# A change to a kernel

A Trainium2 kernel in raw Bass. Each change is traced through the code before it is run; then its result is given, and at the end why.

## The inputs

From the reference program:

~~~python
D_MODEL = 1024
BATCH = 1
SEQ = 1024
DEPTH = 1
DEC_BATCH = 1
DEC_SEQ = 256
PAST_LEN = 128
ATTN_WIDTH = D_MODEL // 2
RWKV_WIDTH = D_MODEL - ATTN_WIDTH
ATTN_HEADS = 4
ATTN_QK_DIM = ATTN_WIDTH // (2 * ATTN_HEADS)
ATTN_V_DIM = 2 * ATTN_QK_DIM
RWKV_HEAD = 64
RWKV_HEADS = RWKV_WIDTH // RWKV_HEAD
DECAY_LORA = 32
AAA_LORA = 32
GATE_LORA = 96
ATTN_COLS = 3 * ATTN_WIDTH
RWKV_COLS = 3 * RWKV_WIDTH + 2 * DECAY_LORA + 2 * AAA_LORA + GATE_LORA
IN_COLS = ATTN_COLS + RWKV_COLS
RWKV_SPLITS = tuple(int(s) for s in np.cumsum([RWKV_WIDTH] * 3 + [DECAY_LORA] * 2 + [AAA_LORA] * 2 + [GATE_LORA])[:-1])
N_EXPERTS = 16
EXPERT_FF = 2 * D_MODEL
CAPACITY_FACTOR = 2
Q_BLOCK = 128
NORM_EPS = 1e-6
GN_EPS = 64e-5
kernel_name = 'hybrid_diffattn_rwkv7_ec_encoder'
_drawn_inputs = setup_inputs
def setup_inputs(seed: int = 0) -> dict:
    key = jax.random.key(seed)
    ks = jax.random.split(key, 32)
    nrm = lambda i, shape, s: jax.random.normal(ks[i], shape, jnp.float32) * s
    L = DEPTH
    return {
        'x_prompt': nrm(0, (BATCH, SEQ, D_MODEL), 1.0),
        'x_sample': nrm(1, (DEC_BATCH, DEC_SEQ, D_MODEL), 1.0),
        'norm1_g': 1.0 + nrm(2, (L, D_MODEL), 0.02),
        'w_in': nrm(3, (L, D_MODEL, IN_COLS), D_MODEL ** -0.5),
        'lambda_qk': nrm(4, (L, 4, ATTN_QK_DIM), 0.1),
        'subln_g': 1.0 + nrm(5, (L, ATTN_V_DIM), 0.02),
        'shift_mu': jax.random.uniform(ks[6], (L, 2, RWKV_COLS), jnp.float32, 0.0, 0.5),
        'w0': jax.random.uniform(ks[7], (L, 2, RWKV_WIDTH), jnp.float32, -6.0, -0.5),
        'w2': nrm(8, (L, 2, DECAY_LORA, RWKV_WIDTH), 0.1 * DECAY_LORA ** -0.5),
        'a0': nrm(9, (L, 2, RWKV_WIDTH), 0.1),
        'a2': nrm(10, (L, 2, AAA_LORA, RWKV_WIDTH), 0.1 * AAA_LORA ** -0.5),
        'g2': nrm(11, (L, GATE_LORA, RWKV_WIDTH), GATE_LORA ** -0.5),
        'k_k': 0.85 + nrm(12, (L, RWKV_WIDTH), 0.02),
        'k_a': 1.0 + nrm(13, (L, RWKV_WIDTH), 0.02),
        'r_k': nrm(14, (L, RWKV_HEADS, RWKV_HEAD), 0.1),
        'lnx_w': 1.0 + nrm(15, (L, RWKV_WIDTH), 0.02),
        'lnx_b': nrm(16, (L, RWKV_WIDTH), 0.02),
        'w_out': nrm(17, (L, D_MODEL, D_MODEL), D_MODEL ** -0.5),
        'norm2_g': 1.0 + nrm(18, (L, D_MODEL), 0.02),
        'w_router': nrm(19, (L, D_MODEL, N_EXPERTS), D_MODEL ** -0.5),
        'w_gate': nrm(20, (L, N_EXPERTS, D_MODEL, EXPERT_FF), D_MODEL ** -0.5),
        'w_up': nrm(21, (L, N_EXPERTS, D_MODEL, EXPERT_FF), D_MODEL ** -0.5),
        'w_down': nrm(22, (L, N_EXPERTS, EXPERT_FF, D_MODEL), EXPERT_FF ** -0.5),
        'final_g': 1.0 + nrm(23, (D_MODEL,), 0.02),
    }
def setup_inputs(seed=0):
    import zlib
    import numpy as np
    out = dict(_drawn_inputs(seed))
    spreads = {}
    factors = {'lambda_qk': 5.417,
     'subln_g': 3.793,
     'w2': 8.0,
     'a0': 3.12,
     'a2': 3.612,
     'k_k': 5.205,
     'k_a': 4.886,
     'lnx_w': 4.621,
     'lnx_b': 7.245,
     'norm2_g': 4.31,
     'final_g': 2.903}
    for name, (base, spread) in spreads.items():
        noise = np.random.default_rng([zlib.crc32(name.encode()), seed]).standard_normal(out[name].shape)
        drawn = base * np.exp(spread * noise) if base else spread * noise
        out[name] = __import__('jax').numpy.asarray(drawn.astype(out[name].dtype))
    for name, factor in factors.items():
        out[name] = (out[name] * factor).astype(out[name].dtype)
    return out
~~~

## The kernel

This version passes the check below. Parts that the changes do not touch are left out, as marked.

~~~python
import math
from contextlib import ExitStack
import concourse.bass as bass
from concourse import mybir
import numpy as np
P = 128
D = 1024
KD = D // P
T0, T1 = 1024, 256
NT = T0 + T1
NTT = NT // P
HEADS_A = 4
AW = 512
RW = 512
RT = RW // P
LORA = 128
GATE = 96
IN_COLS = 3 * AW + 3 * RW + LORA + GATE
ZT = 3 * RT + 2
C = 64
NE = 16
# ... lines 22 to 28 left out
CHUNKS = ((0, 512), (512, 512), (1024, 256))
F_R, F_K, F_V, F_KK, F_SIG, F_IC, F_BONUS, F_GATE = 0, 4, 8, 12, 16, 24, 32, 36
N_FEAT = 40
P_MU = 0
P_W0 = P_MU + 2 * ZT
P_A0 = P_W0 + 2 * RT
P_KK = P_A0 + 2 * RT
P_KA = P_KK + RT
P_RK = P_KA + RT
P_LW = P_RK + RT
P_LB = P_LW + RT
N_PAR = P_LB + RT
BIAS_W = T0 + T0 - P
def build(nc, tokens, gains, sub_g, w_in, lam_qk, par, w2, a2, g2, w_out, w_router,
# ... lines 43 to 49 left out
    feat = nc.dram_tensor("feat", (N_FEAT, P, NT), F32).ap()
    resid = nc.dram_tensor("resid", (NT, D), F32).ap()
    h2 = nc.dram_tensor("h2", (NT, D), F32).ap()
    with ExitStack() as ctx:
        def sb(name, shape, dt=F32):
            return ctx.enter_context(nc.sbuf_tensor(name, shape, dt))
        ident = sb("ident", [P, P])
        onesbd = sb("onesbd", [P, P])
# ... lines 58 to 60 left out
        pars = sb("pars", [P, N_PAR])
        muc = sb("muc", [P, ZT])
        cst = sb("cst", [P, 4])
# ... lines 64 to 69 left out
        def at(off, *dims):
            n = int(np.prod(dims))
            v = arena[:, off:off + n]
            if len(dims) == 1:
                return v
            if len(dims) == 2:
                return v.rearrange("p (a b) -> p a b", b=dims[1])
            if len(dims) == 3:
                return v.rearrange("p (a b c) -> p a b c", b=dims[1], c=dims[2])
            return v.rearrange("p (a b c d) -> p a b c d", b=dims[1], c=dims[2], d=dims[3])
        F16 = mybir.dt.float16
        W_SCALE = 256.0
        Q_SCALE = 0.125
        PRODUCTS = ((0, 0), (0, 1), (1, 0))
        A_, B_, C_, D_ = 0, 10240, 20480, 25600
        E_ = D_ + ZT * NT
        hT2 = at(A_, KD * NT).bitcast(F16).rearrange("p (w k n) -> p w k n", w=2, k=KD)
        qk = at(B_, KD, NT)
        vt = at(C_, NTT, AW)
        zt = at(D_, ZT, NT)
        wraw = [at(B_ + (KD - 2 + b) * NT, KD * P) for b in range(2)]
# ... lines 91 to 97 stand in the diff
        g1 = at(D_ + 5 * D, D)
        wv = at(D_ + 8 * D, KD * AW)
        wv2 = at(D_ + 8 * D + KD * AW, KD * AW).bitcast(F16).rearrange("p (w m) -> p w m", w=2)
        assert D_ + 8 * D + 2 * KD * AW <= E_
        ps = ctx.enter_context(nc.psum_tensor("ps", [P, 8 * 512], F32))
        carry = sb("carry", [P, 4])
        def bank(b, n=512):
            return ps[:, b * 512:b * 512 + n]
        sems = {}
        def sem(name):
            sems[name] = ctx.enter_context(nc.semaphore(name))
            return sems[name]
        consts_in = sem("consts_in")
        tables_in = sem("tables_in")
        eps_ready = sem("eps_ready")
        x_in = [sem(f"x_in{b}") for b in range(2)]
# ... lines 114 to 130 left out
        with nc.Block() as block:
            @block.sync
            def _(sp):
                sp.dma_start(ident[:, :], c_mask[:, 0:P]).then_inc(consts_in, 16)
                sp.dma_start(g1, gains[0:1, :].partition_broadcast(P)).then_inc(consts_in, 16)
                for b in range(2):
                    sp.dma_start(xt[:, b], tokens[b * P:(b + 1) * P, :]).then_inc(x_in[b], 16)
                sp.dma_start(pars[:, :], par).then_inc(consts_in, 16)
                sp.dma_start(wv.rearrange("p (k n) -> p k n", n=AW), w_in[:, 2 * AW:3 * AW].rearrange("(k p) n -> p k n", p=P)).then_inc(wv_in, 16)
                with sp.Fori(1, NTT // 2) as j:
                    for b in range(2):
                        sp.wait_ge(x_free[b], j)
                        sp.dma_start(xt[:, b], tokens[ds((2 * j + b) * P, P), :]).then_inc(x_in[b], 16)
# ... lines 144 to 146 left out
                sp.dma_start(onesbd[:, :], c_mask[:, P:2 * P]).then_inc(tables_in, 16)
                sp.dma_start(subg[:, :], sub_g.partition_broadcast(P)).then_inc(tables_in, 16)
                sp.dma_start(causal[:, :, :].rearrange("p a b -> p (a b)"),
                             c_mask[:, 2 * P:2 * P + 4 * C]).then_inc(tables_in, 16)
                sp.dma_start(lvl[:, :, :, :].rearrange("p a b c -> p (a b c)"),
                             c_mask[:, 2 * P + 4 * C:2 * P + (4 + 2 * len(LEVELS)) * C]).then_inc(tables_in, 16)
                sp.dma_start(lamr[:, 0:256], lam_qk.partition_broadcast(P)).then_inc(tables_in, 16)
# ... lines 154 to 174 left out
            def _(act):
                act.wait_ge(eps_ready, 1)
                def pair(j):
                    for b in range(2):
# ... lines 179 to 181 left out
                        act.activation(small[:, 2 + b:3 + b], small[:, b:b + 1], ACT.Sqrt,
                                       bias=cst[:, 0:1], scale=1.0 / D).then_inc(rms_ready, 1)
# ... lines 184 to 195 left out
                def weights_hi(n, b):
                    act.wait_ge(w_in_in[b], 16 * n + 16)
                    act.activation(wb2[:, b, 0], wraw[b], ACT.Copy, scale=W_SCALE).then_inc(w_in_hi, 1)
# ... lines 199 to 216 left out
                def keep_qk(j, b, more):
# ... lines 218 to 220 left out
                    act.activation(qk[:, 2 * j + b, :], ps[:, b * 2048:b * 2048 + NT], ACT.Copy,
                                   scale=(Q_SCALE if 2 * j + b < HEADS_A else 1.0) / W_SCALE).then_inc(proj_out, 1)
# ... lines 223 to 226 left out
            def _(v):
# ... lines 228 to 253 left out
                def weights_lo(j, b):
                    v.wait_ge(w_in_hi, 2 * j + b + 2)
                    v.scalar_tensor_tensor(wb2[:, b, 1], wraw[b], W_SCALE, wb2[:, b, 0],
                                           ALU.mult, ALU.subtract).then_inc(w_in_split, 1)
# ... lines 258 to 270 left out
                with v.Fori(0, ZT // 2) as j:
                    for b in range(2):
# ... lines 273 to 278 left out
                        for step in range(3):
                            for o, c, n in ((1, 0, T0), (T0 + 2, T0, T1)):
                                dst = zt[:, ds(2 * j + b, 1), c:c + n].rearrange("p a b -> p (a b)")
                                if step == 0:
                                    v.tensor_scalar(dst, zpad[:, b, o:o + n], small[:, 8:9], None, ALU.mult)
                                else:
                                    src = zpad[:, b, o - 1:o - 1 + n] if step == 1 else zpad[:, b, o + 1:o + 1 + n]
# ... lines 286 to 294 left out
            def _(pe):
# ... lines 296 to 325 left out
                def project(b):
                    for o, c in CHUNKS:
                        for k in range(KD):
                            for n, (w, x) in enumerate(PRODUCTS):
# ... lines 330 to 334 left out
                    pe.wait_ge(w_in_split, b + 2)
                    project(b)
                with pe.Fori(1, ZT // 2 + 4) as j:
                    for b in range(2):
# ... lines 339 to 446 stand in the diff
                                    lamr[:, 128 * n + 64:128 * n + 128], ALU.mult)
# ... lines 448 to 485 stand in the diff
                v.tensor_scalar(cst[:, 2:3], small[:, 20:21], -LAMBDA_INIT, None, ALU.add)
        bias = [at(E_ + 2 * KD * P, BIAS_W)] + [at(A_ + 4096 + h * BIAS_W, BIAS_W) for h in range(HEADS_A - 1)]
        assert 4096 + (HEADS_A - 1) * BIAS_W <= B_ - A_
        bias_in = sem("bias_in")
        more_bias_in = sem("more_bias_in")
        sc = at(D_ + 2 * NT, 2, 2, T0)
        pd = at(D_ + 2 * NT + 4 * T0, 2, T0)
        pdT = at(D_ + 2 * NT + 6 * T0, 2, KD, P)
        oraw = at(D_ + 2 * NT + 8 * T0, HEADS_A, NTT, P)
        ojunk = at(A_ + 2048, P)
        ostat = at(A_ + 2048 + P, 3, HEADS_A * NTT)
        NR = 5
# ... lines 498 to 512 left out
        with nc.Block() as block:
# ... lines 514 to 568 left out
            def _(act):
                def probs(u):
                    n = units[u][2]
                    for m in range(2):
                        act.wait_ge(scores_read, 2 * u + m + 1)
                        act.activation(sc[:, u % 2, m, 0:n], sc[:, u % 2, m, 0:n], ACT.Exp,
                                       bias=srow[:, u % NR, m:m + 1],
# ... lines 576 to 598 left out
                act.activation(ostat[:, 1], ostat[:, 0], ACT.Sqrt, bias=cst[:, 0:1],
                               scale=1.0 / P).then_inc(act_small, 1)
# ... lines 601 to 649 left out
        yacc = at(B_ + RT * NT, RT, NT)
# ... lines 651 to 738 left out
        with nc.Block() as block:
# ... lines 740 to 900 left out
            def _(v):
                def items(x):
# ... lines 903 to 942 left out
                def step(g):
# ... lines 944 to 968 left out
                    for c in range(2):
# ... lines 970 to 975 left out
                        for d in range(2):
# ... lines 977 to 980 left out
                            first = tokens_of(g, d) + place(d, c) * C
# ... lines 982 to 1004 left out
                    v.drain().then_inc(state_ready[d], 1)
                    blocks(0, d)
                v.wait_ge(zeroed, 1)
                for g in range(NG):
# ... lines 1009 to 1016 stand in the diff
        o8 = D_ + (KD + 2) * D
        x6 = at(o8, 2, D)
        ot2 = at(o8 + 2 * D, 2 * KD * P).bitcast(F16).rearrange("p (b x k n) -> p b x k n", b=2, x=2, k=KD)
        h6 = at(o8 + 4 * D, 2, D)
        hT6 = at(o8 + 6 * D, 2, KD, P)
        o9 = o8 + 8 * D
        wr = at(o9, KD, NE)
        g2n = at(o9 + KD * NE, D)
        junk6 = at(o9 + KD * NE + D, D)
        logit = at(o9 + KD * NE + 2 * D, NTT, NE)
# ... lines 1027 to 1116 stand in the diff
        ring = [at(A_ + n * WCH, WCH) for n in range(RING)]
        ot_ready = sem("ot_ready")
        out_psum = sem("out_psum")
        x2_ready = sem("x2_ready")
# ... lines 1121 to 1140 left out
        with nc.Block() as block:
            @block.sync
            def _(sp):
# ... lines 1144 to 1151 left out
                with sp.Fori(0, NTT // 2 - 1) as j:
                    for b in range(2):
                        store(j, b)
                        sp.wait_ge(x2_stored[b], 16 * j + 16)
                        sp.dma_start(x6[:, b], tokens[ds((2 * j + b + 2) * P, P), :]).then_inc(x6_in[b], 16)
# ... lines 1157 to 1162 left out
            def _(pool):
                with pool.Fori(0, NTT // 2) as j:
                    for b in range(2):
                        pool.wait_ge(out_psum, 2 * j + b + 1)
                        src = qk[:, :, ds((2 * j + b) * P, P)]
                        pool.tensor_copy(ot2[:, b, 0], src)
                        pool.drain()
                        pool.tensor_tensor(ot2[:, b, 1], src, ot2[:, b, 0], ALU.subtract).then_inc(ot_ready, 1)
# ... lines 1171 to 1177 stand in the diff
                            ins = pe.matmul(bank(2 * b + half), ot2[:, b, x, k],
                                            wo2[:, k, w, half * 512:(half + 1) * 512],
                                            start=(k == 0 and n == 0), stop=(k == KD - 1 and n == 2))
                    return ins
                def turn(t, b):
                    pe.wait_ge(h6_ready, t + 1)
                    for k in range(KD):
                        o = (4 + k // 4) * 512 + (k % 4) * P
                        ins = pe.transpose(ps[:, o:o + P], h6[:, b, k * P:(k + 1) * P], ident[:, :])
# ... lines 1187 to 1209 left out
                for t in range(NTT):
                    if t >= 2:
                        pe.wait_ge(affT_read, t - 1)
                    pe.transpose(ps[0:NE, (t % 2) * 512:(t % 2) * 512 + P], logit[:, t], ident[:, :]).then_inc(affT_psum, 1)
            @block.scalar
            def _(act):
                act.drain().then_inc(logit_read, 1)
                def root(t, b):
                    act.wait_ge(x2_ready, t + 1)
                    act.activation(junk6, x6[:, b], ACT.Square, accum_out=small[:, b:b + 1])
                    act.drain()
                    act.activation(small[:, 2 + b:3 + b], small[:, b:b + 1], ACT.Sqrt,
                                   bias=cst[:, 0:1], scale=1.0 / D).then_inc(rms6_ready, 1)
                def keep(t, b):
# ... lines 1224 to 1227 left out
                    act.copy(logit[:, ds(t, 1)].rearrange("p a b -> p (a b)"),
                             bank(6, NE)).then_inc(logit_read, 1)
                root(0, 0)
                with act.Fori(0, NTT // 2 - 1) as j:
                    for b in range(2):
                        keep(j * 2 + b, b)
                        root(j * 2 + (b + 1), 1 - b)
                keep(NTT - 2, 0)
                root(NTT - 1, 1)
# ... lines 1237 to 1240 left out
                for t in range(NTT):
                    act.wait_ge(affT_psum, t + 1)
                    act.copy(aff[:, t * P:(t + 1) * P],
                             ps[0:NE, (t % 2) * 512:(t % 2) * 512 + P]).then_inc(affT_read, 1)
            @block.vector
# ... lines 1246 to 1252 stand in the diff
                        v.wait_ge(x6_in[b], 16 * j + 16)
                        v.scalar_tensor_tensor(x6[:, b], ps[:, b * 1024:(b + 1) * 1024], 1.0 / W_SCALE,
                                               x6[:, b], ALU.mult, ALU.add).then_inc(x2_ready, 1)
                        v.wait_ge(rms6_ready, 2 * j + b + 1)
                        v.reciprocal(small[:, 4 + b:5 + b], small[:, 2 + b:3 + b])
                        v.drain()
                        v.wait_ge(h6_stored[b], 16 * j + 16)
                        v.scalar_tensor_tensor(h6[:, b], x6[:, b], small[:, 4 + b:5 + b], g2n,
                                               ALU.mult, ALU.mult).then_inc(h6_ready, 1)
# ... lines 1262 to 1292 left out
        NFT = FF // P
# ... lines 1294 to 1323 left out
        with nc.Block() as block:
# ... lines 1325 to 1367 left out
            def _(pe):
# ... lines 1369 to 1399 left out
                def down(e):
                    pe.wait_ge(y_gated, e + 1)
                    for c in range(8):
# ... lines 1403 to 1413 left out
                        for f in range(2):
                            n = 2 * c + f
                            for i, (pw, px) in enumerate(PASSES):
                                first, last = n == 0 and i == 0, n == NFT - 1 and i == 2
# ... lines 1418 to 1479 left out
            def _(v):
                def lo(k, e, pieces):
                    for q in pieces:
                        v.wait_ge(w_hi, NP * NK * e + (NP * k + q + 1))
                        v.scalar_tensor_tensor(split[k % SPLIT][:, WCH + q * PW:WCH + (q + 1) * PW],
                                               ring[k % RING][:, q * PW:(q + 1) * PW], W_SCALE,
                                               split[k % SPLIT][:, q * PW:(q + 1) * PW],
                                               ALU.mult, ALU.subtract).then_inc(w_split, 1)
# ... lines 1488 to 1500 left out
                def expert(e, last):
# ... lines 1502 to 1505 left out
                    for n in range(NFT):
# ... lines 1507 to 1514 left out
                        v.tensor_tensor(hid2[:, 1, n], h32[:, n % 2], hid2[:, 0, n], ALU.subtract).then_inc(hid_ready, 1)
# ... lines 1516 to 1557 left out
                    lo(k, 0, range(NP))
                with again(v, 0, NE - 1) as e:
                    expert(e, False)
                expert(NE - 1, True)
# ... lines 1562 to 1568 stand in the diff
        with nc.Block() as block:
            @block.sync
# ... lines 1571 to 1579 stand in the diff
                sp.wait_ge(out_stored, 16 * NTT)
# ... lines 1581 to 1594 stand in the diff
                    v.drain()
                    v.scalar_tensor_tensor(xf[:, t], xf[:, t], small[:, 32 + t:33 + t], gf,
                                           ALU.mult, ALU.mult).then_inc(yf_ready, 1)
def masks():
# ... lines 1599 to 1603 left out
        before = row < col if d == 0 else row > col
        cols += [before, before | (row == col)]
    for d in range(2):
        for m in LEVELS:
            same = row // (2 * m) == col // (2 * m)
            first, second = (row, col) if d == 0 else (col, row)
# ... lines 1610 to 1645 left out
~~~

## The check

Each version is built for the chip and then run in the instruction-level simulator with its race detector on. The run must end, and the outputs must be finite and agree with the reference within bounds. A version can fail by a data race, a semaphore race, a deadlock, NaN or inf, wrong values, a read of memory that it has not written, or a refusal by the build. The simulator fills memory that was never written with NaN and refuses most reads of bytes that still belong to an earlier tile.

## Change 1, to the kernel above

~~~diff
--- before.py
+++ after.py
@@ -91,7 +91,7 @@
         wraw3 = [w.rearrange("p (k n) -> p k n", n=P) for w in wraw]
         wb2 = at(E_, 2 * KD * P).bitcast(F16).rearrange("p (b w m) -> p b w m", b=2, w=2)
         zpad = at(E_ + 2 * KD * P, 2, NT + 3)
-        loraw = at(E_, 4 * RW)
+        loraw = at(E_, RW)
         xt = at(D_, 2, D)
         hb = at(D_ + 2 * D, 2, D)
         junk = at(D_ + 4 * D, D)
@@ -339,108 +339,174 @@
                         pe.wait_ge(w_in_split, 2 * j + b + 2)
                         pe.wait_ge(proj_out, 2 * j + b - 1)
                         project(b)
-        sq = at(A_, 2, NT)
-        oba = at(A_ + 2 * NT, 2, NT)
+        sqk = at(A_, 2, NT)
+        rk = at(A_ + 2 * NT, 2, NT)
         obv = at(A_ + 4 * NT, 2, NT)
-        tmp = at(A_ + 6 * NT, 2, NT)
+        oba = [at(E_ + 2 * KD * P, 4, 512), at(A_ + 6 * NT, 4, 512)]
+        krs = at(A_ + 6 * NT + 4 * 512, RT, NTT, 2)
+        assert 6 * NT + 4 * 512 + RT * NTT * 2 <= B_ - A_
         lora_in = sem("lora_in")
-        loraw_zero = sem("loraw_zero")
         tanh_done = sem("tanh_done")
-        sq_ready = sem("sq_ready")
-        pre_psum = sem("pre_psum")
-        root_ready = sem("root_ready")
-        pset_read = sem("pset_read")
-        oba_full = sem("oba_full")
-        obv_full = sem("obv_full")
+        squared = sem("squared")
+        var_psum = sem("var_psum")
+        std_ready = sem("std_ready")
+        rstd_ready = sem("rstd_ready")
+        rk_ready = sem("rk_ready")
+        lora_psum = sem("lora_psum")
+        lora_read = sem("lora_read")
+        chunk_psum = sem("chunk_psum")
+        chunk_read = sem("chunk_read")
         oba_stored = [sem(f"oba_stored{b}") for b in range(2)]
         obv_stored = [sem(f"obv_stored{b}") for b in range(2)]
         act_small = sem("act_small")
         lam_dot = sem("lam_dot")
-        items = []
-        for f in range(RT):
-            items.append(("kk", f, 0, F_KK + f))
-            for d in range(2):
-                items.append(("sig", f, d, F_SIG + RT * d + f))
-                items.append(("ic", f, d, F_IC + RT * d + f))
-                if d == 0:
-                    items.append(("bonus", f, 0, F_BONUS + f))
-            items.append(("gate", f, 0, F_GATE + f))
-        sums = [n for n in range(len(items)) if items[n][0] in ("kk", "bonus")]
-        acts = [n for n in range(len(items)) if n not in sums]
-        n_sums = [sum(1 for x in items[:n] if x[0] in ("kk", "bonus")) for n in range(len(items) + 1)]
         Z_LORA, Z_GATE = 3 * RT, 3 * RT + 1
+        JOBS = (("gate", 0), ("gate", 1), ("kk", 0), ("bonus", 0), ("kk", 1), ("bonus", 1),
+                ("kk", 2), ("bonus", 2), ("gate", 2), ("kk", 3), ("bonus", 3), ("gate", 3))
+        F_OF = {"kk": F_KK, "bonus": F_BONUS, "gate": F_GATE}
+        LGROUP = [(f, o, c) for f in range(RT) for o, c in CHUNKS]
+        JB = 4
         with nc.Block() as block:
             @block.sync
             def _(sp):
-                sp.wait_ge(loraw_zero, 1)
                 for n, w in enumerate((w2[0], w2[1], a2[0], a2[1])):
-                    sp.dma_start(loraw[32 * n:32 * n + 32, RW * n:RW * (n + 1)], w).then_inc(lora_in, 16)
+                    sp.dma_start(loraw[32 * n:32 * n + 32, :], w).then_inc(lora_in, 16)
                 sp.dma_start(g2s[:, :], g2).then_inc(lora_in, 16)
-                for a, n in enumerate(acts):
-                    sp.wait_ge(oba_full, a + 1)
-                    sp.dma_start(feat[items[n][3]], oba[:, a % 2]).then_inc(oba_stored[a % 2], 16)
+                for g, (f, o, c) in enumerate(LGROUP):
+                    sp.wait_ge(lora_read, 4 * g + 4)
+                    sp.dma_start(feat[F_SIG + f:F_SIG + f + 3 * RT + 1:RT, :, o:o + c].rearrange("t p n -> p t n"),
+                                 oba[g % 2][:, :, 0:c]).then_inc(oba_stored[g % 2], 16)
                 for b in range(2):
-                    sp.wait_ge(oba_stored[b], 16 * len(acts[b::2]))
+                    sp.wait_ge(oba_stored[b], 16 * (len(LGROUP) // 2))
             @block.gpsimd
             def _(pool):
-                for s, n in enumerate(sums):
-                    pool.wait_ge(obv_full, s + 1)
-                    pool.dma_start(feat[items[n][3]], obv[:, s % 2]).then_inc(obv_stored[s % 2], 16)
+                for q, (what, f) in enumerate(JOBS):
+                    pool.wait_ge(chunk_read, 3 * q + 3)
+                    pool.dma_start(feat[F_OF[what] + f], obv[:, q % 2]).then_inc(obv_stored[q % 2], 16)
                 for b in range(2):
-                    pool.wait_ge(obv_stored[b], 16 * len(sums[b::2]))
+                    pool.wait_ge(obv_stored[b], 16 * (len(JOBS) // 2))
                 pool.wait_ge(z_stored, 16)
             @block.tensor
             def _(pe):
+                head_col = onesbd[:, :].rearrange("p (a b) -> p a b", b=C)[:, :, 0]
                 pe.wait_ge(tables_in, 5 * 16)
-                for n, (what, f, d, _) in enumerate(items):
-                    if what in ("kk", "bonus"):
-                        pe.wait_ge(sq_ready, n_sums[n + 1])
-                    if n >= 2:
-                        pe.wait_ge(pset_read, n - 1)
-                    if n == acts[0]:
+                def lora(g):
+                    f, o, c = LGROUP[g]
+                    if g == 0:
                         pe.wait_ge(tanh_done, 1)
                         pe.wait_ge(lora_in, 5 * 16)
-                    for o, c in CHUNKS:
-                        dst = ps[:, (n % 2) * 2048 + o:(n % 2) * 2048 + o + c]
-                        if what in ("kk", "bonus"):
-                            ins = pe.matmul(dst, onesbd[:, :], sq[:, n_sums[n] % 2, o:o + c], start=True, stop=True)
-                        elif what == "gate":
+                    for n in range(4):
+                        if g:
+                            pe.wait_ge(lora_read, 4 * g + n - 3)
+                        pe.matmul(bank(n, c), loraw[32 * n:32 * n + 32, f * P:(f + 1) * P],
+                                  zt[32 * n:32 * n + 32, Z_LORA, o:o + c], start=True, stop=True
+                                  ).then_inc(lora_psum, 1)
+                def head_sums(f):
+                    pe.wait_ge(squared, f + 1)
+                    for t in range(NTT):
+                        o = 7 * 512 + 2 * (NTT * f + t)
+                        ins = pe.matmul(ps[:, o:o + 2], sqk[:, f % 2, t * P:(t + 1) * P], head_col,
+                                        start=True, stop=True)
+                    ins.then_inc(var_psum, 1)
+                def job(q):
+                    what, f = JOBS[q]
+                    if what == "kk":
+                        pe.wait_ge(rstd_ready, 1)
+                    elif what == "bonus":
+                        pe.wait_ge(rk_ready, f + 1)
+                    for n, (o, c) in enumerate(CHUNKS):
+                        if q:
+                            pe.wait_ge(chunk_read, 3 * q + n - 2)
+                        dst = ps[:, JB * 512 + o:JB * 512 + o + c]
+                        if what == "gate":
                             ins = pe.matmul(dst, g2s[:, f * P:(f + 1) * P], zt[0:GATE, Z_GATE, o:o + c],
                                             start=True, stop=True)
+                        elif what == "bonus":
+                            ins = pe.matmul(dst, onesbd[:, :], rk[:, f % 2, o:o + c], start=True, stop=True)
                         else:
-                            w = (d if what == "sig" else 2 + d) * RW + f * P
-                            ins = pe.matmul(dst, loraw[:, w:w + P], zt[:, Z_LORA, o:o + c], start=True, stop=True)
-                    ins.then_inc(pre_psum, 1)
+                            for t in range(o // P, (o + c) // P):
+                                for h in range(2):
+                                    x = JB * 512 + t * P
+                                    ins = pe.matmul(ps[C * h:C * h + C, x:x + P],
+                                                    krs[:, f, t, h:h + 1].broadcast_to([P, C]),
+                                                    ident[:, :], start=True, stop=True)
+                        ins.then_inc(chunk_psum, 1)
+                lora(0)
+                head_sums(0)
+                lora(1)
+                head_sums(1)
+                lora(2)
+                job(0)
+                lora(3)
+                head_sums(2)
+                lora(4)
+                job(1)
+                head_sums(3)
+                lora(5)
+                lora(6)
+                for q in range(2, len(JOBS)):
+                    job(q)
+                    if q + 5 < len(LGROUP):
+                        lora(q + 5)
             @block.scalar
             def _(act):
                 act.activation(zt[0:64, Z_LORA, :], zt[0:64, Z_LORA, :], ACT.Tanh)
                 act.activation(zt[0:GATE, Z_GATE, :], zt[0:GATE, Z_GATE, :], ACT.Sigmoid).then_inc(tanh_done, 1)
+                def sigmoids(g):
+                    f, o, c = LGROUP[g]
+                    if g >= 2:
+                        act.wait_ge(oba_stored[g % 2], 16 * (g // 2))
+                    for n, first in enumerate((P_W0, P_W0 + RT, P_A0, P_A0 + RT)):
+                        act.wait_ge(lora_psum, 4 * g + n + 1)
+                        act.activation(oba[g % 2][:, n, 0:c], bank(n, c), ACT.Sigmoid,
+                                       bias=pars[:, first + f:first + f + 1]).then_inc(lora_read, 1)
+                for g in range(5):
+                    sigmoids(g)
+                act.wait_ge(var_psum, RT)
+                act.activation(krs.rearrange("p f a b -> p (f a b)"), bank(7, 2 * NTT * RT),
+                               ACT.Sqrt).then_inc(std_ready, 1)
+                for g in range(5, len(LGROUP)):
+                    sigmoids(g)
                 act.wait_ge(lam_dot, 1)
                 act.activation(small[:, 18:20], small[:, 16:18], ACT.Exp).then_inc(act_small, 1)
-                for n, (what, f, d, _) in enumerate(items):
-                    src = ps[:, (n % 2) * 2048:(n % 2) * 2048 + NT]
-                    act.wait_ge(pre_psum, n + 1)
-                    if what in ("kk", "bonus"):
-                        i = n_sums[n]
-                        if i >= 2:
-                            act.wait_ge(obv_full, i - 1)
-                        act.activation(tmp[:, i % 2], src, ACT.Sqrt if what == "kk" else ACT.Copy)
-                        act.drain().then_inc(root_ready, 1)
-                    else:
-                        a = n - n_sums[n]
-                        if a >= 2:
-                            act.wait_ge(oba_stored[a % 2], 16 * (a // 2))
-                        if what == "gate":
-                            act.copy(oba[:, a % 2], src)
-                        else:
-                            first = P_W0 if what == "sig" else P_A0
-                            act.activation(oba[:, a % 2], src, ACT.Sigmoid,
-                                           bias=pars[:, first + RT * d + f:first + RT * d + f + 1])
-                        act.drain().then_inc(oba_full, 1)
-                    act.drain().then_inc(pset_read, 1)
             @block.vector
             def _(v):
-                v.memset(loraw, 0.0).then_inc(loraw_zero, 1)
+                def square(f):
+                    dst = sqk[:, f % 2]
+                    if f >= 2:
+                        v.wait_ge(var_psum, f - 1)
+                    v.tensor_scalar(dst, zt[:, RT + f], pars[:, P_KK + f:P_KK + f + 1], None, ALU.mult)
+                    v.drain()
+                    v.tensor_tensor(dst, dst, dst, ALU.mult).then_inc(squared, 1)
+                def weighted(f):
+                    if f >= 2:
+                        v.wait_ge(chunk_psum, 3 * JOBS.index(("bonus", f - 2)) + 3)
+                    v.scalar_tensor_tensor(rk[:, f % 2], zt[:, f], pars[:, P_RK + f:P_RK + f + 1], zt[:, RT + f],
+                                           ALU.mult, ALU.mult).then_inc(rk_ready, 1)
+                def invert():
+                    x = krs.rearrange("p f a b -> p (f a b)")
+                    v.wait_ge(std_ready, 1)
+                    v.tensor_scalar(x, x, 1e-12, None, ALU.max)
+                    v.drain()
+                    v.reciprocal(x, x).then_inc(rstd_ready, 1)
+                def job(q):
+                    what, f = JOBS[q]
+                    if q >= 2:
+                        v.wait_ge(obv_stored[q % 2], 16 * (q // 2))
+                    for n, (o, c) in enumerate(CHUNKS):
+                        v.wait_ge(chunk_psum, 3 * q + n + 1)
+                        dst, src = obv[:, q % 2, o:o + c], ps[:, JB * 512 + o:JB * 512 + o + c]
+                        if what == "gate":
+                            ins = v.tensor_copy(dst, src)
+                        elif what == "bonus":
+                            ins = v.tensor_tensor(dst, src, zt[:, 2 * RT + f, o:o + c], ALU.mult)
+                        else:
+                            ins = v.scalar_tensor_tensor(dst, zt[:, RT + f, o:o + c], pars[:, P_KK + f:P_KK + f + 1],
+                                                         src, ALU.mult, ALU.mult)
+                        ins.then_inc(chunk_read, 1)
+                square(0)
+                square(1)
+                weighted(0)
                 v.wait_ge(tables_in, 5 * 16)
                 for n in range(2):
                     v.tensor_tensor(lamr[:, 256 + 64 * n:320 + 64 * n], lamr[:, 128 * n:128 * n + 64],
@@ -448,38 +514,17 @@
                 v.drain()
                 v.tensor_reduce(small[:, 16:18], lamr[:, 256:384].rearrange("p (a b) -> p a b", b=64),
                                 AX, ALU.add).then_inc(lam_dot, 1)
-                def operand(n):
-                    what, f, _, _ = items[n]
-                    if n_sums[n] >= 2:
-                        last = [m for m in range(n) if items[m][0] in ("kk", "bonus")][-2]
-                        v.wait_ge(pre_psum, last + 1)
-                    dst = sq[:, n_sums[n] % 2]
-                    if what == "kk":
-                        v.tensor_scalar(dst, zt[:, RT + f], pars[:, P_KK + f:P_KK + f + 1], None, ALU.mult)
-                        v.drain()
-                        v.tensor_tensor(dst, dst, dst, ALU.mult).then_inc(sq_ready, 1)
-                    else:
-                        v.scalar_tensor_tensor(dst, zt[:, f], pars[:, P_RK + f:P_RK + f + 1], zt[:, RT + f],
-                                               ALU.mult, ALU.mult).then_inc(sq_ready, 1)
-                operand(sums[0])
-                for s, n in enumerate(sums):
-                    if s + 1 < len(sums):
-                        operand(sums[s + 1])
-                    what, f, _, _ = items[n]
-                    v.wait_ge(root_ready, s + 1)
-                    if what == "kk":
-                        v.tensor_scalar(tmp[:, s % 2], tmp[:, s % 2], 1e-12, None, ALU.max)
-                        v.drain()
-                        v.reciprocal(tmp[:, s % 2], tmp[:, s % 2])
-                        v.drain()
-                    if s >= 2:
-                        v.wait_ge(obv_stored[s % 2], 16 * (s // 2))
-                    if what == "kk":
-                        v.scalar_tensor_tensor(obv[:, s % 2], zt[:, RT + f], pars[:, P_KK + f:P_KK + f + 1],
-                                               tmp[:, s % 2], ALU.mult, ALU.mult)
-                    else:
-                        v.tensor_tensor(obv[:, s % 2], tmp[:, s % 2], zt[:, 2 * RT + f], ALU.mult)
-                    v.drain().then_inc(obv_full, 1)
+                square(2)
+                square(3)
+                job(0)
+                weighted(1)
+                job(1)
+                invert()
+                for q in range(2, len(JOBS)):
+                    job(q)
+                    what, f = JOBS[q]
+                    if what == "bonus" and f + 2 < RT:
+                        weighted(f + 2)
                 v.wait_ge(act_small, 1)
                 v.tensor_tensor(small[:, 20:21], small[:, 19:20], small[:, 18:19], ALU.subtract)
                 v.drain()
@@ -1009,8 +1054,8 @@
                     step(g)
         bonus = at(A_, RT, NT)
         gate = at(R2, RT, NT)
-        cen = at(A_ + RT * NT, 2, NT)
-        csq = at(A_ + (RT + 2) * NT, 2, NT)
+        csq = at(A_ + RT * NT, 2, NT)
+        rstd = at(A_ + (RT + 2) * NT, 2, NTT, 2)
         wo_raw = at(D_ + 2 * D, KD, D)
         assert KD == 2 * RT
         wo2 = at(D_, KD * D).bitcast(F16).rearrange("p (k w n) -> p k w n", k=KD, w=2)
@@ -1027,90 +1072,130 @@
         lstat = at(o9 + KD * NE + 2 * D + NTT * NE, 2, NTT)
         aff = at(o9 + KD * NE + 2 * D + NTT * NE + 2 * NTT, NT)[0:NE]
         assert o9 + KD * NE + 2 * D + NTT * NE + 2 * NTT + NT <= E_ + 2 * KD * P + 2 * (NT + 3)
-        inv_s = at(o9 + KD * NE + D, 2, NT)
-        assert o9 + KD * NE + D + 2 * NT <= E_ + 2 * KD * P + 2 * (NT + 3)
         post_in = sem("post_in")
-        wo_in = sem("wo_in")
+        wo_in = [sem(f"wo_in{b}") for b in range(2)]
         wo_hi = sem("wo_hi")
         wo_lo = sem("wo_lo")
         x6_in = [sem(f"x6_in{b}") for b in range(2)]
         normed_ready = sem("normed_ready")
         sum_psum = sem("sum_psum")
         centred = sem("centred")
-        var_psum = sem("var_psum")
-        std_ready = sem("std_ready")
-        post_done = sem("post_done")
+        rstd_psum = sem("rstd_psum")
         with nc.Block() as block:
             @block.sync
             def _(sp):
                 sp.dma_start(bonus, feat[F_BONUS:F_BONUS + RT].rearrange("t p n -> p t n")).then_inc(post_in, 16)
                 sp.dma_start(gate, feat[F_GATE:F_GATE + RT].rearrange("t p n -> p t n")).then_inc(post_in, 16)
-                sp.dma_start(wo_raw, w_out.rearrange("(k p) n -> p k n", p=P)).then_inc(wo_in, 16)
-                sp.dma_start(wr, w_router.rearrange("(k p) n -> p k n", p=P)).then_inc(wo_in, 16)
-                sp.dma_start(g2n, gains[1:2, :].partition_broadcast(P)).then_inc(wo_in, 16)
+                for b in range(2):
+                    sp.dma_start(wo_raw[:, RT * b:RT * b + RT], w_out[RT * b * P:(RT * b + RT) * P]
+                                 .rearrange("(k p) n -> p k n", p=P)).then_inc(wo_in[b], 16)
                 for b in range(2):
                     sp.dma_start(x6[:, b], tokens[b * P:(b + 1) * P, :]).then_inc(x6_in[b], 16)
+                sp.dma_start(g2n, gains[1:2, :].partition_broadcast(P)).then_inc(tables_in, 16)
+                sp.dma_start(wr, w_router.rearrange("(k p) n -> p k n", p=P)).then_inc(tables_in, 16)
             @block.gpsimd
             def _(pool):
                 pool.wait_ge(post_in, 32)
-                for f in range(RT):
-                    for k in (2 * f, 2 * f + 1):
-                        pool.wait_ge(wo_hi, k + 1)
-                        pool.tensor_tensor(wo2[:, k, 1], wo_raw[:, k], wo2[:, k, 0], ALU.subtract).then_inc(wo_lo, 1)
+                for f in range(RT - 1):
                     pool.wait_ge(normed_ready, f + 1)
-                    pool.tensor_tensor(yacc[:, f], cen[:, f % 2], gate[:, f], ALU.mult).then_inc(post_done, 1)
+                    pool.tensor_tensor(yacc[:, f], yacc[:, f], gate[:, f], ALU.mult)
             @block.tensor
             def _(pe):
-                def head_sum(b, src):
-                    for o, c in CHUNKS:
-                        ins = pe.matmul(ps[:, b * 2048 + o:b * 2048 + o + c], onesbd[:, :], src[:, o:o + c],
-                                        start=True, stop=True)
-                    return ins
-                for f in range(RT):
+                head_col = onesbd[:, :].rearrange("p (a b) -> p a b", b=C)[:, :, 0]
+                def head_sum(f):
                     if f:
                         pe.wait_ge(centred, f)
-                    head_sum(0, yacc[:, f]).then_inc(sum_psum, 1)
-                    pe.wait_ge(std_ready, 2 * f + 1)
-                    head_sum(1, csq[:, f % 2]).then_inc(var_psum, 1)
+                    for o, c in CHUNKS:
+                        ins = pe.matmul(ps[:, o:o + c], onesbd[:, :], yacc[:, f, o:o + c], start=True, stop=True)
+                    ins.then_inc(sum_psum, 1)
+                def token_var(f):
+                    pe.wait_ge(squared, RT + f + 1)
+                    for t in range(NTT):
+                        o = (3 + 4 * (f % 2)) * 512 + 2 * t
+                        ins = pe.matmul(ps[:, o:o + 2], csq[:, f % 2, t * P:(t + 1) * P], head_col,
+                                        start=True, stop=True)
+                    ins.then_inc(var_psum, 1)
+                def spread(f):
+                    pe.wait_ge(rstd_ready, f + 2)
+                    if f:
+                        pe.wait_ge(normed_ready, f)
+                    for t in range(NTT):
+                        for h in range(2):
+                            ins = pe.matmul(ps[C * h:C * h + C, 2048 + t * P:2048 + (t + 1) * P],
+                                            rstd[:, f % 2, t, h:h + 1].broadcast_to([P, C]),
+                                            ident[:, :], start=True, stop=True)
+                    ins.then_inc(rstd_psum, 1)
+                head_sum(0)
+                head_sum(1)
+                token_var(0)
+                for f in range(RT):
+                    if f + 2 < RT:
+                        head_sum(f + 2)
+                    spread(f)
+                    if f + 1 < RT:
+                        token_var(f + 1)
             @block.scalar
             def _(act):
-                for f in range(RT):
+                def square(f):
                     act.wait_ge(centred, f + 1)
-                    act.activation(csq[:, f % 2], cen[:, f % 2], ACT.Square).then_inc(std_ready, 1)
-                    act.wait_ge(var_psum, f + 1)
+                    act.activation(csq[:, f % 2], yacc[:, f], ACT.Square).then_inc(squared, 1)
+                def root(f):
+                    act.wait_ge(var_psum, RT + f + 1)
                     if f >= 2:
-                        act.wait_ge(normed_ready, f - 1)
-                    act.activation(inv_s[:, f % 2], ps[:, 2048:2048 + NT], ACT.Sqrt, bias=cst[:, 1:2],
-                                   scale=1.0 / 64).then_inc(std_ready, 1)
-                    if f == 0:
-                        act.wait_ge(wo_in, 48)
-                    for k in (2 * f, 2 * f + 1):
-                        act.activation(wo_raw[:, k], wo_raw[:, k], ACT.Copy, scale=W_SCALE)
-                        act.drain()
+                        act.wait_ge(rstd_psum, f - 1)
+                    act.activation(rstd[:, f % 2].rearrange("p a b -> p (a b)"),
+                                   bank(3 + 4 * (f % 2), 2 * NTT), ACT.Sqrt, bias=cst[:, 1:2],
+                                   scale=1.0 / C).then_inc(std_ready, 1)
+                def weights_hi(b):
+                    act.wait_ge(wo_in[b], 16)
+                    for k in range(RT * b, RT * b + RT):
                         if k >= 2:
                             act.wait_ge(wo_lo, k - 1)
-                        act.copy(wo2[:, k, 0], wo_raw[:, k]).then_inc(wo_hi, 1)
+                        act.activation(wo2[:, k, 0], wo_raw[:, k], ACT.Copy, scale=W_SCALE).then_inc(wo_hi, 1)
+                square(0)
+                for f in range(RT):
+                    if f + 1 < RT:
+                        square(f + 1)
+                    root(f)
+                    if f >= 2:
+                        weights_hi(f - 2)
             @block.vector
             def _(v):
                 def centre(f):
                     v.wait_ge(sum_psum, f + 1)
+                    v.scalar_tensor_tensor(yacc[:, f], ps[:, 0:NT], -1.0 / C, yacc[:, f],
+                                           ALU.mult, ALU.add).then_inc(centred, 1)
+                def invert(f):
+                    v.wait_ge(std_ready, f + 2)
+                    x = rstd[:, f % 2].rearrange("p a b -> p (a b)")
+                    v.reciprocal(x, x).then_inc(rstd_ready, 1)
+                def normed(f):
+                    y = yacc[:, f]
+                    v.wait_ge(rstd_psum, f + 1)
+                    v.scalar_tensor_tensor(y, y, pars[:, P_LW + f:P_LW + f + 1], ps[:, 2048:2048 + NT],
+                                           ALU.mult, ALU.mult)
+                    v.drain()
+                    if f == 0:
+                        v.wait_ge(post_in, 32)
+                    v.scalar_tensor_tensor(y, y, pars[:, P_LB + f:P_LB + f + 1], bonus[:, f],
+                                           ALU.add, ALU.add).then_inc(normed_ready, 1)
+                def weights_lo(b):
+                    for k in range(RT * b, RT * b + RT):
+                        v.wait_ge(wo_hi, k + 1)
+                        v.scalar_tensor_tensor(wo2[:, k, 1], wo_raw[:, k], W_SCALE, wo2[:, k, 0],
+                                               ALU.mult, ALU.subtract).then_inc(wo_lo, 1)
+                centre(0)
+                centre(1)
+                for f in range(RT):
+                    invert(f)
+                    if f + 2 < RT:
+                        centre(f + 2)
+                    normed(f)
+                    if f == RT - 1:
+                        v.drain()
+                        v.tensor_tensor(yacc[:, f], yacc[:, f], gate[:, f], ALU.mult)
                     if f >= 2:
-                        v.wait_ge(post_done, f - 1)
-                    v.scalar_tensor_tensor(cen[:, f % 2], ps[:, 0:NT], -1.0 / 64, yacc[:, f],
-                                           ALU.mult, ALU.add).then_inc(centred, 1)
-                centre(0)
-                v.wait_ge(post_in, 32)
-                for f in range(RT):
-                    if f + 1 < RT:
-                        centre(f + 1)
-                    v.wait_ge(std_ready, 2 * f + 2)
-                    v.reciprocal(inv_s[:, f % 2], inv_s[:, f % 2])
-                    v.drain()
-                    v.scalar_tensor_tensor(cen[:, f % 2], cen[:, f % 2], pars[:, P_LW + f:P_LW + f + 1],
-                                           inv_s[:, f % 2], ALU.mult, ALU.mult)
-                    v.drain()
-                    v.scalar_tensor_tensor(cen[:, f % 2], cen[:, f % 2], pars[:, P_LB + f:P_LB + f + 1],
-                                           bonus[:, f], ALU.add, ALU.add).then_inc(normed_ready, 1)
+                        weights_lo(f - 2)
         RING = 6
         AHEAD = 5
         WCH = 2048
@@ -1171,7 +1256,7 @@
             @block.tensor
             def _(pe):
                 pe.drain().then_inc(out_psum, 2)
-                pe.wait_ge(wo_in, 48)
+                pe.wait_ge(tables_in, 7 * 16)
                 def project(t, b, half):
                     for k in range(KD):
                         for n, (x, w) in enumerate(PRODUCTS):
@@ -1246,7 +1331,7 @@
             def _(v):
                 for b in range(2):
                     v.drain().then_inc(h6_stored[b], 16)
-                v.wait_ge(wo_in, 48)
+                v.wait_ge(tables_in, 7 * 16)
                 with v.Fori(0, NTT // 2) as j:
                     for b in range(2):
                         v.wait_ge(out_psum, 2 * j + b + 3)
@@ -1562,7 +1647,9 @@
         xf = at(A_, NTT, D)
         gf = at(D_ + 4 * D, D)
         jf = at(D_ + 5 * D, D)
-        xf_in = [sem(f"xf_in{b}") for b in range(NTT // 2)]
+        xf_in = sem("xf_in")
+        XF = [(x_in[0], 16 * (NTT // 2)), (x_in[1], 16 * (NTT // 2)), (x6_in[0], 16 * (NTT // 2)),
+              (x6_in[1], 16 * (NTT // 2)), (xf_in, 0)]
         rmsf = sem("rmsf")
         yf_ready = sem("yf_ready")
         out_stored = sem("out_stored")
@@ -1571,9 +1658,9 @@
             def _(sp):
                 for b in range(NTT // 2):
                     sp.dma_start(xf[:, 2 * b:2 * b + 2], resid[2 * b * P:(2 * b + 2) * P, :]
-                                 .rearrange("(t p) n -> p t n", p=P)).then_inc(xf_in[b], 16)
+                                 .rearrange("(t p) n -> p t n", p=P)).then_inc(XF[b][0], 16)
                     if b == 0:
-                        sp.dma_start(gf, gains[2:3, :].partition_broadcast(P)).then_inc(xf_in[0], 16)
+                        sp.dma_start(gf, gains[2:3, :].partition_broadcast(P)).then_inc(tables_in, 16)
                 for t in range(NTT):
                     sp.wait_ge(yf_ready, t + 1)
                     sp.dma_start(out[t * P:(t + 1) * P, :], xf[:, t]).then_inc(out_stored, 16)
@@ -1581,14 +1668,14 @@
             @block.scalar
             def _(act):
                 for t in range(NTT):
-                    act.wait_ge(xf_in[t // 2], 32 if t < 2 else 16)
+                    act.wait_ge(XF[t // 2][0], XF[t // 2][1] + 16)
                     act.activation(jf, xf[:, t], ACT.Square, accum_out=small[:, t:t + 1])
                     act.drain()
                     act.activation(small[:, 16 + t:17 + t], small[:, t:t + 1], ACT.Sqrt,
                                    bias=cst[:, 0:1], scale=1.0 / D).then_inc(rmsf, 1)
             @block.vector
             def _(v):
-                v.wait_ge(xf_in[0], 32)
+                v.wait_ge(tables_in, 8 * 16)
                 for t in range(NTT):
                     v.wait_ge(rmsf, t + 1)
                     v.reciprocal(small[:, 32 + t:33 + t], small[:, 16 + t:17 + t])
~~~

### Trace

1. The hunks in order.
 - Hunk 1: `loraw` shrinks from 4*RW to RW words at E_.
 - Hunk 2 (feature block): new buffers `sqk`, `rk`, `oba`, `krs`; lora groups use banks 0-3, jobs use banks 4-6, key sums use bank 7. New semaphores include `squared`, `lora_psum`/`lora_read`, `chunk_psum`/`chunk_read`, `std_ready`, `rstd_ready`.
 - Hunk 3: the old `operand` loop becomes squares, jobs and `invert`.
 - Hunk 4: `cen` goes; `csq` moves and `rstd` is new.
 - Hunk 5 (post block): `inv_s` goes, `wo_in` is split in two, `g2n` and `wr` count on `tables_in`, `yacc` is updated in place, and the low weight halves move to the vector engine.
 - Hunks 6 and 7: waits become `tables_in` 7*16.
 - Hunks 8 to 10: the final block reuses `x_in`, `x6_in` and `tables_in`.

2. Space in A_ (10240 words, NT = 1280). `sqk` is 0-2560, `rk` 2560-5120, `obv` 5120-7680, `oba[1]` 7680-9728, and `krs` 9728-9808. The other `oba` starts at E_+2048 and takes 2048 of zpad's 2566 words, clear of `loraw` at E_..E_+512. No overlap.

3. Is `loraw` fully written without the memset? The four DMAs fill rows 0-31, 32-63, 64-95 and 96-127, 512 columns each. `lora` reads `loraw[32 * n:32 * n + 32, f * P:(f + 1) * P]` after `lora_in` 80 (four plus `g2s`). The weight order w2[0], w2[1], a2[0], a2[1] matches the zt rows and the biases P_W0, P_W0+RT, P_A0, P_A0+RT. Both operands start at partition 32n, the row tile positions 0/32/64/96 in the Trainium skill's TensorE page. That skill's PSUM page warns of different row tiles in one bank; here tile n always writes bank n, so neighbouring tiles never share one. Closed.

4. Lora handshakes. For g=1, n=0 PE waits `lora_read` 1; for g=6, n=2 it waits 23 = 4*5+3, the read of group 5's bank 2; for g=11, n=3 it waits 44, which is all of group 10. `oba_stored[g % 2]` at 16*(g//2) covers group g-2: 16 for g=2, 80 for g=11. SP issues group g+2's store only after the activations that waited for store g, so one semaphore never has two stores in flight. The slice `F_SIG + f:F_SIG + f + 13:4` with f=3 gives 19, 23, 27, 31: sig d0, sig d1, ic d0, ic d1. Closed.

5. Key norms. Each matmul has `sqk` as stationary [feature, token] and `head_col` as [128, 2], columns 0 and 64 of the block-diagonal ones. Output is [token, head] at column 2*(10f+t), last 78-79 of bank 7. The square root reads 80 columns in the same (f, t, h) order after `var_psum` 4, when no write to bank 7 remains. `start=True` clears bits and not data, as the PSUM page states, so earlier columns survive.
 The spread then forms krs[n,h] on rows 64h..64h+63 via `ident`: out[m,n] = krs[n,h]. The two outputs begin at partitions 0 and 64, separate quadrants and one row tile. Values and legality hold.

6. Can the feature block lock? PE: lora 0, sums 0, lora 1, sums 1, lora 2, job 0, lora 3, sums 2, lora 4, job 1, sums 3, lora 5, lora 6. Vector: `square(2)` needs `var_psum` 1 and `square(3)` needs 2, both before job 0 on PE; then job 0, job 1, and `invert` waiting for the root. The scalar engine runs groups 0-4, then waits `var_psum` 4. Of the reads, PE needs only those of job 0 and groups up to 3 to reach sums 3. Lora 5 needs group 4 read; lora 6 needs sigmoids(5), after the root. Jobs 2 to 6 then carry lora 7 to 11. No cycle.

7. Job slots. Job q chunk n waits `chunk_read` 3q+n-2: 1 for job 1 chunk 0, 33 for job 11 chunk 2, the read of the same chunk in job q-1. `obv` slot waits are 16 at q=2 and 80 at q=11. `weighted(2)` waits `chunk_psum` 12, the end of job 3 (bonus 0); `weighted(3)` waits 18, the end of job 5. Their `rk_ready` counts 3 and 4 arrive before jobs 7 and 10. Every gate job follows lora(0), hence `tanh_done`. Vector reads banks 4-6, scalar reads 0-3 and 7. Closed.

8. Post block, carried counts. `squared`, `var_psum` enter at 4; waits are RT+f+1. `std_ready` and `rstd_ready` enter at 1; waits are f+2. Each matches.

9. Post block hazards. `head_sum(2)` waits `centred` 2, so banks 0-2 have been read. Variances alternate banks 3 and 7; `token_var(2)` reuses bank 3 after `spread(1)`, whose `rstd_ready` 3 implies root(0) finished. `square(2)` rewrites `csq[0]` after root(0) waited `var_psum` 5. `root(2)` rewrites `rstd[0]` after `rstd_psum` 1. `spread(1)` waits `normed_ready` 1 before banks 4-6. In-place `yacc[f]` is changed by `normed(f)` only after `rstd_psum` f+1, which chains back through `squared` and `centred`, so the square's read is ordered too. Pool multiplies after `normed_ready`; for f=3 vector drains first.

10. Does that block progress? PE: sum 0, sum 1, var 0, sum 2, spread 0, var 1, sum 3, spread 1, var 2, spread 2, var 3, spread 3. Vector at f=0 does invert(0), centre(2), normed(0), so sum 3's `centred` 3 precedes normed(0). At f=2 root(2) precedes `weights_hi(0)`, letting vector pass normed(2) and reach `weights_lo(0)`. With k=2, hi waits `wo_lo` 1 and vector supplies it after `wo_hi` 1. Root(3) follows, then the second half. No cycle.

11. Does the weight overlay survive? wo2[k] occupies D_+1024k; wo_raw[k] starts at D_+2048+1024k, so wo2[k] covers raw[k-2]. Hi k waits `wo_lo` k-1, meaning low k-2 has read raw[k-2]. For k=4 that is 3; for k=7, 6. The second DMA lands at D_+6144 and up, clear of wo2[0..3]. Raw is no longer scaled in place, and `W_SCALE` in the low instruction restores raw*256 - hi.

12. `tables_in`: five earlier, seven after `g2n` and `wr`, eight after `gf`; each wait needs every increment issued so far. `x_in[b]` made 1+4 increments = 80, matching 16*5; `x6_in[b]` likewise 1+4 = 80. The final waits are 96, 96, 96, 96 and 16. Closed on the printed increments; omitted lines may use these names, which cannot be judged.

13. The slots, counts, banks and formulas agree, and no fault was found. The riskiest new access is the in-place `yacc[f]`, closed by `v.wait_ge(rstd_psum, f + 1)`. The remaining doubt is builder acceptance of the zero-step stationary operand and strided slice, on which the Trainium skill does not say. The forecast is a pass.

Verdict before the run: it passes the check (chance of passing: 82 in 100).

### Result

The version passed the check.

## Why change 1 passed

A near version failed with a data race:

~~~text
PsumBankConflict: PSUM bank conflict (core 0): Activation READ(ps) and the earlier PE WRITE(ps) both use PSUM bank 7, partitions 0-31, and nothing orders them: the earlier instruction is PE instruction #1966 and engine Activation is only synchronized with PE instructions through #1957.
Prior Instruction I-1408 :  PE Matmult out=[dt.float32@ps_set+3654:[[4096, 128], [1, 2]]] in=[dt.float32@onesbd_set:[[128, 128], [64, 2]], dt.float32@arena_set+1920:[[48140, 128], [1, 128]]] start_tensor_calc=True stop_tensor_calc=True tile_size=(128, 128) tile_position=(0, 0) 
[cut]
~~~

From that version to this one (the hunks that bear on the fault; 10 others are left out):

~~~diff
--- before.py
+++ after.py
@@ -463,10 +463,8 @@
                 for g in range(5):
                     sigmoids(g)
-                for f in range(RT):
-                    act.wait_ge(var_psum, f + 1)
-                    act.activation(krs[:, f].rearrange("p a b -> p (a b)"),
-                                   ps[:, 7 * 512 + 2 * NTT * f:7 * 512 + 2 * NTT * (f + 1)],
-                                   ACT.Sqrt).then_inc(std_ready, 1)
-                for g in range(5, len(LORA)):
+                act.wait_ge(var_psum, RT)
+                act.activation(krs.rearrange("p f a b -> p (f a b)"), bank(7, 2 * NTT * RT),
+                               ACT.Sqrt).then_inc(std_ready, 1)
+                for g in range(5, len(LGROUP)):
                     sigmoids(g)
                 act.wait_ge(lam_dot, 1)
~~~

The easiest place to break is bank 7 in the feature block. `head_sums(f)` writes 20 columns of it per f, and ACT reads the bank back. PE emits `head_sums(3)` only after `lora(4)` and `job(1)`. This version reads once, after `act.wait_ge(var_psum, RT)`, that is 4, when PE has no bank 7 write left in that block.

The near version rooted each f after `act.wait_ge(var_psum, f + 1)`. Its reads for f = 0, 1 and 2 needed counts of at most 3, so `head_sums(3)` could write other columns of the bank meanwhile. The message's output, `ps_set+3654`, is 3584 + 70: f = 3, t = 5. Its input, `arena_set+1920`, is 1280 + 640, the same tile. The message does not say which f the read had, but the f = 3 read waited for count 4, which covers this write, so it was one of those three. Disjoint columns do not help: the rule, from the PSUM skill page and the message, is bank and 32-partition quadrant.

The post block alternates banks 3 and 7, and PE issues `token_var(f + 1)` only after `spread(f)`, whose `rstd_ready` wait follows the read by `root(f)`. `token_var(2)` returns to bank 3 only after `spread(1)` has waited for `rstd_ready` 3, which follows `root(0)`. Elsewhere, `lora` and `job` wait for each bank's previous read.

The trace in hindsight. The forecast was right. Step 5 decided it: the square root reads "after `var_psum` 4, when no write to bank 7 remains", which is exactly what the near version lacked. Step 6 shows that the late wait locks nothing, step 10 shows that the post block progresses, and step 9 covers the alternating banks. Step 12 leaned on left-out lines for other uses of the reused semaphores; the pass shows no conflict there in the simulator. The pass also settles step 13's doubt about the builder accepting the zero-step stationary operand and the strided slice; behaviour on a chip was not run.

To carry over. When several matmul groups pack their results into different columns of one PSUM bank and another engine reads them, check that each read waits for the last write to that bank and quadrant, not just for the group it consumes, or that every later write there waits for the read.
